# A change to a kernel

A Trainium2 kernel in Tile for eight cores. Each change is traced through the code before it is run; then its result is given, and at the end why.

## The inputs

From the reference program:

~~~python
D_MODEL = 1024
BATCH = 1
SEQ = 256
DEPTH = 2
CHUNK = 64
Q_BLOCK = 128
EPS = 1e-6
A_HEADS = 4
A_DK = 64
A_DV = 2 * A_DK
B_HEADS = 4
B_DH = 64
IDX_HEADS = 8
IDX_DIM = 32
DSA_TOPK_MAX = 256
C_HEADS = 4
C_Q_LORA = 256
C_KV_LORA = 128
C_NOPE = 32
C_ROPE = 16
C_DV = 64
ROPE_THETA = 10000.0
REL_BUCKETS = 32
REL_MAX_DIST = 128
N_GROUPS = 4
EXPERTS_PER_GROUP = 8
N_EXPERTS = N_GROUPS * EXPERTS_PER_GROUP
TOP_K_IN_GROUP = 2
D_EXPERT = 512
MOE_BLOCK = 256
IN_SPLITS = (A_HEADS * 2 * A_DK, A_HEADS * 2 * A_DK, A_HEADS * A_DV,
             B_HEADS * B_DH, B_HEADS * B_DH, B_HEADS * B_DH,
             IDX_HEADS * IDX_DIM, IDX_DIM, IDX_HEADS,
             C_Q_LORA, C_KV_LORA, C_ROPE)
D_IN = sum(IN_SPLITS)
D_MIX = A_HEADS * A_DV + B_HEADS * B_DH + C_HEADS * C_DV
kernel_name = "hymba_style_diff_dsa_mla_hiermoe"
_drawn_inputs = setup_float32
def setup_float32(seed: int = 0) -> dict:
    key = jax.random.key(0)
    ks = jax.random.split(key, 24)
    f32 = jnp.float32
    def nrm(k, shape, scale):
        return jax.random.normal(k, shape, f32) * scale
    def gain(k, shape):
        return 1.0 + 0.02 * jax.random.normal(k, shape, f32)
    return {
        "x": nrm(ks[0], (BATCH, SEQ, D_MODEL), 1.0),
        "w_in": nrm(ks[1], (DEPTH, D_MODEL, D_IN), D_MODEL ** -0.5),
        "w_out": nrm(ks[2], (DEPTH, D_MIX, D_MODEL), D_MIX ** -0.5),
        "norm_mix": gain(ks[3], (DEPTH, D_MODEL)),
        "norm_ffn": gain(ks[4], (DEPTH, D_MODEL)),
        "rel_bias": nrm(ks[5], (REL_BUCKETS, A_HEADS + B_HEADS), 0.5),
        "lam_q1": nrm(ks[6], (DEPTH, A_DK), 0.1),
        "lam_k1": nrm(ks[7], (DEPTH, A_DK), 0.1),
        "lam_q2": nrm(ks[8], (DEPTH, A_DK), 0.1),
        "lam_k2": nrm(ks[9], (DEPTH, A_DK), 0.1),
        "diff_subln": gain(ks[10], (DEPTH, A_DV)),
        "mla_q_norm": gain(ks[11], (DEPTH, C_Q_LORA)),
        "mla_kv_norm": gain(ks[12], (DEPTH, C_KV_LORA)),
        "w_uq": nrm(ks[13], (DEPTH, C_Q_LORA, C_HEADS * (C_NOPE + C_ROPE)), C_Q_LORA ** -0.5),
        "w_ukv": nrm(ks[14], (DEPTH, C_KV_LORA, C_HEADS * (C_NOPE + C_DV)), C_KV_LORA ** -0.5),
        "w_group": nrm(ks[15], (DEPTH, D_MODEL, N_GROUPS), D_MODEL ** -0.5),
        "b_group": nrm(ks[16], (DEPTH, N_GROUPS), 0.01),
        "w_expert": nrm(ks[17], (DEPTH, D_MODEL, N_EXPERTS), D_MODEL ** -0.5),
        "b_expert": nrm(ks[18], (DEPTH, N_EXPERTS), 0.01),
        "w_gate": nrm(ks[19], (DEPTH, N_EXPERTS, D_MODEL, D_EXPERT), D_MODEL ** -0.5),
        "w_up": nrm(ks[20], (DEPTH, N_EXPERTS, D_MODEL, D_EXPERT), D_MODEL ** -0.5),
        "w_down": nrm(ks[21], (DEPTH, N_EXPERTS, D_EXPERT, D_MODEL), D_EXPERT ** -0.5),
        "norm_final": gain(ks[22], (D_MODEL,)),
    }
def setup_float32(seed=0):
    import zlib
    import numpy as np
    out = dict(_drawn_inputs(seed))
    spreads = {}
    factors = {'mla_q_norm': 4.51,
     'mla_kv_norm': 3.78,
     'b_group': 4.081,
     'b_expert': 3.679,
     'norm_final': 8.009,
     'lam_q2': 4.663}
    for name, (base, spread) in spreads.items():
        noise = np.random.default_rng([zlib.crc32(name.encode()), seed]).standard_normal(out[name].shape)
        drawn = base * np.exp(spread * noise) if base else spread * noise
        out[name] = __import__('jax').numpy.asarray(drawn.astype(out[name].dtype))
    for name, factor in factors.items():
        out[name] = (out[name] * factor).astype(out[name].dtype)
    return out
def setup_inputs():
    return {k: jnp.asarray(v).astype(jnp.bfloat16) for k, v in setup_float32(0).items()}
~~~

## The kernel

This version passes the check below. Parts that the changes do not touch are left out, as marked.

~~~python
import math
import numpy as np
import ml_dtypes
from concourse import mybir
import concourse.bass as bass
import concourse.tile as tile
BF = mybir.dt.bfloat16
F32 = mybir.dt.float32
HF = mybir.dt.float16
I32 = mybir.dt.int32
Op = mybir.AluOpType
AF = mybir.ActivationFunctionType
AX = mybir.AxisListType
GROUPS = [list(range(8))]
NEG = -1.0e30
EPS = 1e-6
RING = 14
DEPTH_OUT = 3
def input_shard_spec():
    ax = ("core_a", "core_b", "hbm")
    return {
        "w_gate": (None, ax, None, None),
        "w_up": (None, ax, None, None),
        "w_down": (None, ax, None, None),
    }
def _bucket(rel):
    half, exact = 16, 8
    ret = np.where(rel > 0, half, 0)
    n = np.abs(rel)
    nf = np.maximum(n, 1).astype(np.float32)
    large = exact + (
        np.log(nf / np.float32(exact)).astype(np.float32) / np.float32(math.log(128 / exact)) * np.float32(half - exact)
    ).astype(np.int32)
    large = np.minimum(large, half - 1)
    return ret + np.where(n < exact, n, large)
def _consts():
    p = np.arange(128)
    c = {}
    c["ident"] = np.eye(128)
    c["flip"] = np.eye(128)[::-1]
    c["upper"] = (p[:, None] < p[None, :]).astype(np.float64)
    c["ones"] = np.ones((128, 128))
    r, t = p // 16, p % 16
    m = np.arange(32)
    c["sely"] = ((r[:, None] % 2 == m[None, :] // 16) & (t[:, None] == m[None, :] % 16)).astype(np.float64)
    c["selm"] = (t[:, None] == np.arange(16)[None, :]).astype(np.float64)
    c["iota1"] = np.broadcast_to(np.arange(1, 33), (128, 32))
    off, parts, pos = {}, [], 0
    for k, v in c.items():
        off[k] = (pos, v.shape[1])
        parts.append(v)
        pos += v.shape[1]
    packed = np.concatenate(parts, axis=1).astype(ml_dtypes.bfloat16)
    q = np.arange(256)
    mask = np.where((q[None, :] // 64) <= (q[:, None] // 64), 0.0, NEG).astype(ml_dtypes.bfloat16)
    ang = q[:, None].astype(np.float32) * (10000.0 ** (-np.arange(0, 16, 2, dtype=np.float32) / 16))[None, :]
    cos, sin = np.cos(ang), np.sin(ang)
    rope = np.concatenate([cos, cos, -sin, sin], axis=1).astype(np.float32)
    g = np.arange(128)
    tok = np.stack([32 * (g // 16) + 16 * h + g % 16 for h in range(2)])
    oh = np.zeros((2, 32, 512), dtype=ml_dtypes.bfloat16)
    for h in range(2):
        oh[h, _bucket(np.arange(512) - 255 - 16 * h), np.arange(512)] = 1.0
    return packed, off, oh, mask[tok[:, ::-1]], rope[tok], rope.reshape(2, 128, 32)
def kernel(tc, ins, outs):
    nc = tc.nc
    packed, coff, ohc, maskc, ropeqc, ropekc = _consts()
    dconst = nc.inline_tensor(packed, name="cpack")
    doh = nc.inline_tensor(ohc, name="coh")
    dmask = nc.inline_tensor(maskc, name="cmask")
    dropeq = nc.inline_tensor(ropeqc, name="cropeq")
    dropek = nc.inline_tensor(ropekc, name="cropek")
    emask_np = (np.arange(128)[:, None] // 32 == np.arange(4)[None, :]).astype(np.float32)
    pid = nc.sync.partition_id()
    half, hd = pid % 2, pid // 2
    vpid = nc.vector.partition_id()
    vhalf = vpid % 2
    import contextlib
    with contextlib.ExitStack() as st:
        cst = st.enter_context(tc.sbuf_pool(name="cst", bufs=1))
        wp = st.enter_context(tc.sbuf_pool(name="wp", bufs=1))
        ring = st.enter_context(tc.sbuf_pool(name="ring", bufs=RING))
        wk = st.enter_context(tc.sbuf_pool(name="wk", bufs=1))
        w2 = st.enter_context(tc.sbuf_pool(name="w2", bufs=1))
        psp = st.enter_context(tc.psum_pool(name="psp", bufs=8))
        dr = st.enter_context(tc.tile_pool(name="dr", bufs=1, space=bass.MemoryType.DRAM))
        def bank(shape=(128, 512), dt=F32):
            return psp.tile(list(shape), dt, name="bank", tag="bank")
        dep = mybir.DependencyInfo(mybir.DependencyClass.Sync, mybir.DependencyReason.DATA)
        chain = []
        def chained(out, in_):
            d = nc.sync.dma_start(out=out, in_=in_)
            if len(chain) >= DEPTH_OUT:
                tc.add_manual_dep(d.ins, chain[-DEPTH_OUT].ins.name, dep, reason="pace")
            chain.append(d)
        def plain(o, i):
            nc.sync.dma_start(out=o, in_=i)
        x = ins["x"]
        xt = wk.tile([128, 2, 1024], BF, name="xt", tag="bigx")
        for j in range(2):
            plain(xt[:, j, :], x[0][128 * j : 128 * j + 128, :])
        cb = cst.tile([128, packed.shape[1]], BF, name="cb")
        nc.scalar.dma_start(out=cb[:], in_=dconst[:, :])
        C = {k: cb[:, o : o + n] for k, (o, n) in coff.items()}
        ident = C["ident"]
        gmx = cst.tile([16, 128], BF, name="gmx")
        nc.scalar.dma_start(out=gmx[:], in_=ins["norm_mix"][:, :].flatten().rearrange("(r c) -> r c", c=128))
        mhalf = cst.tile([128, 4], F32, name="mhalf")
        nc.gpsimd.memset(mhalf[:], -0.5)
        warm = cst.tile([128, 1], F32, name="warm")
        nc.scalar.activation(warm[:], mhalf[:, 0:1], AF.Exp)
        wz, wqk, wob, wuq, wukv, wr_b = {}, {}, {}, {}, {}, {}
        def load_attn_weights(l, dma):
            wv = ins["w_in"][l].rearrange("(k p) f -> p k f", p=128)
            wz[l] = wp.tile([128, 8, 888], BF, name="wz", tag="wz")
            wqk[l] = wp.tile([128, 8, 384], BF, name="wqk", tag="wqk")
            dma(wz[l][:, :, 0:296], wv[:, :, 2304:2600])
            dma(wz[l][:, :, 296:696], wv[:, :, 2600:3000])
            dma(wz[l][:, :, 696:824], wv[:, :, bass.ds(hd * 128 + 1024, 128)])
            dma(wqk[l][:, :, 0:128], wv[:, :, bass.ds(hd * 128, 128)])
            dma(wqk[l][:, :, 128:256], wv[:, :, bass.ds(hd * 128 + 512, 128)])
            dma(wqk[l][:, :, 256:320], wv[:, :, bass.ds(hd * 64 + 1536, 64)])
            dma(wqk[l][:, :, 320:384], wv[:, :, bass.ds(hd * 64 + 1792, 64)])
            dma(wz[l][:, :, 824:888], wv[:, :, bass.ds(hd * 64 + 2048, 64)])
            wuq[l] = wp.tile([128, 2, 48], BF, name="wuq", tag="wuq")
            dma(wuq[l][:], ins["w_uq"][l].rearrange("(k p) f -> p k f", p=128)[:, :, bass.ds(hd * 48, 48)])
            wukv[l] = wp.tile([128, 96], BF, name="wukv", tag="wukv")
            dma(wukv[l][:], ins["w_ukv"][l][:, bass.ds(hd * 96, 96)])
        def load_out_weights(l, dma):
            wob[l] = wp.tile([128, 2, 1024], BF, name="wob", tag="wob")
            dma(wob[l][:, 0, :], ins["w_out"][l][bass.ds(hd * 128, 128), :])
            dma(wob[l][0:64, 1, :], ins["w_out"][l][bass.ds(hd * 64 + 512, 64), :])
            dma(wob[l][64:128, 1, :], ins["w_out"][l][bass.ds(hd * 64 + 768, 64), :])
            wr_b[l] = wp.tile([128, 8, 36], BF, name="wrb", tag="wrb")
            dma(wr_b[l][:, :, 0:4], ins["w_group"][l].rearrange("(k p) f -> p k f", p=128))
            dma(wr_b[l][:, :, 4:36], ins["w_expert"][l].rearrange("(k p) f -> p k f", p=128))
        load_attn_weights(0, plain)
        xo = wk.tile([32, 1024], BF, name="xo", tag="xrow")
        plain(xo[:], x[0][bass.ds(pid * 32, 32), :])
        oht = cst.tile([32, 512], BF, name="oht")
        plain(oht[:], doh[bass.ds(half, 1), :, :].rearrange("o p f -> (o p) f"))
        tab = cst.tile([32, 2], BF, name="tab")
        with nc.allow_non_contiguous_dma("tiny table columns"):
            plain(tab[:, 0:1], ins["rel_bias"][:, bass.ds(hd, 1)])
            plain(tab[:, 1:2], ins["rel_bias"][:, bass.ds(hd + 4, 1)])
        maskt = cst.tile([128, 256], BF, name="maskt")
        plain(maskt[:], dmask[bass.ds(half, 1), :, :].rearrange("o p f -> (o p) f"))
        gst = cst.tile([32, 128], BF, name="gst")
        def rows(name, r0, n):
            src = ins[name]
            flat = src[:, :].flatten() if len(src.shape) == 2 else src[:]
            plain(gst[r0 : r0 + n, :], flat.rearrange("(r c) -> r c", c=128))
        rows("mla_q_norm", 26, 4)
        rows("mla_kv_norm", 30, 2)
        rows("norm_ffn", 0, 16)
        rows("norm_final", 16, 8)
        rows("diff_subln", 24, 2)
        ropeq = cst.tile([128, 32], F32, name="ropeq")
        plain(ropeq[:], dropeq[bass.ds(half, 1), :, :].rearrange("o p f -> (o p) f"))
        ropek = cst.tile([128, 2, 32], F32, name="ropek")
        plain(ropek[:], dropek[:, :, :].rearrange("j p f -> p j f"))
        lamt = wk.tile([128, 4, 128], BF, name="lamt", tag="hh")
        for i, n in enumerate(("lam_q1", "lam_k1", "lam_q2", "lam_k2")):
            plain(lamt[:, i, :], ins[n][:, :].flatten().partition_broadcast(128))
        rbias = cst.tile([32, 2, 36], BF, name="rbias")
        for l in range(2):
            plain(rbias[:, l, 0:4], ins["b_group"][l].partition_broadcast(32))
            plain(rbias[:, l, 4:36], ins["b_expert"][l].partition_broadcast(32))
        identh = cst.tile([128, 128], HF, name="identh")
        nc.gpsimd.tensor_copy(identh[:], ident)
        gTm = cst.tile([128, 16], F32, name="gTm")
# ... lines 172 to 175 left out
        hT = wk.tile([128, 256, 8], HF, name="hT", tag="hT")
        junk = wk.tile([128, 2, 1024], BF, name="junk", tag="ypart")
        tps = []
        for j in range(2):
            ssx = wk.tile([128, 1], F32, name=f"ssx{j}")
# ... lines 181 to 184 left out
            rx = wk.tile([128, 1], F32, name=f"rx{j}")
            nc.gpsimd.tensor_scalar(rx[:], ssx[:], EPS, 0.0, Op.add, Op.add)
            rx2 = wk.tile([128, 1], F32, name=f"rx2{j}")
            nc.gpsimd.tensor_tensor(rx2[:], rx[:], mhalf[:, 0:1], Op.pow)
            dgx = wk.tile([128, 128], HF, name=f"dgx{j}")
            nc.vector.tensor_scalar(dgx[:], identh[:], rx2[:], 0.0, Op.mult, Op.add)
            for q4 in range(2):
                tp = bank((128, 4, 128))
                for k in range(4):
                    nc.tensor.matmul(tp[:, k, :], lhsT=xt[:, j, 512 * q4 + 128 * k : 512 * q4 + 128 * k + 128], rhs=dgx[:], start=True, stop=True)
                nd = 4 if q4 == 0 else 2
                ks = slice(4 * q4, 4 * q4 + nd)
                nc.vector.tensor_tensor(
                    hT[:, 128 * j : 128 * j + 128, ks].rearrange("p t k -> p k t"),
                    tp[:, 0:nd, :],
                    g_mix[0][:, ks].unsqueeze(2).to_broadcast([128, nd, 128]),
                    Op.mult,
                )
                for k in range(nd, 4):
                    kk = 4 * q4 + k
                    nc.scalar.activation(hT[:, 128 * j : 128 * j + 128, kk], tp[:, k, :], AF.Identity, scale=g_mix[0][:, kk : kk + 1])
        xT = wk.tile([128, 8, 32], F32, name="xT0")
        tpo = bank((128, 8, 32), BF)
        for k in range(8):
            nc.tensor.transpose(tpo[:, k, :], xo[:, 128 * k : 128 * k + 128], ident[0:32, 0:32])
        nc.scalar.copy(xT[:], tpo[:])
        gT = cst.tile([128, 32], F32, name="gT")
        gps = bank((128, 32), BF)
        nc.tensor.transpose(gps[:, :], gst[:, :], ident[0:32, 0:32])
        nc.vector.tensor_copy(gT[:], gps[:, :])
        g_ffn = [gT[:, 8 * l : 8 + 8 * l] for l in range(2)]
# ... lines 216 to 218 left out
        iota1f = cst.tile([128, 32], F32, name="iota1f")
        nc.gpsimd.tensor_copy(iota1f[:], C["iota1"])
        onesf = cst.tile([128, 128], F32, name="onesf")
        nc.gpsimd.memset(onesf[:], 1.0)
        iota32 = cst.tile([32, 32], F32, name="iota32")
        nc.gpsimd.tensor_scalar(iota32[:], C["iota1"][0:32, :], -1.0, 0.0, Op.add, Op.add)
        identf = cst.tile([128, 128], F32, name="identf")
        nc.gpsimd.tensor_copy(identf[:], ident)
        oneh = cst.tile([128, 1], HF, name="oneh")
        nc.gpsimd.memset(oneh[:], 1.0)
        lam_init = [0.8 - 0.6 * math.exp(-0.3 * l) for l in range(2)]
        nlam = cst.tile([128, 2], F32, name="nlam")
        g_sub = cst.tile([128, 2], F32, name="g_sub")
        lp = wk.tile([128, 2, 128], F32, name="lp", tag="xgf")
        ls = cst.tile([128, 2, 2], F32, name="ls")
        nc.gpsimd.tensor_tensor(lp[:, 0, :], lamt[:, 0, :], lamt[:, 1, :], Op.mult)
        nc.gpsimd.tensor_tensor(lp[:, 1, :], lamt[:, 2, :], lamt[:, 3, :], Op.mult)
        nc.vector.tensor_reduce(ls[:], lp[:].rearrange("p a (l d) -> p a l d", l=2), AX.X, Op.add)
        le = cst.tile([128, 2, 2], F32, name="le")
        nc.scalar.activation(le[:], ls[:], AF.Exp)
        ld = cst.tile([128, 2], F32, name="ld")
# ... lines 240 to 243 left out
        rbf = cst.tile([32, 2, 36], F32, name="rbf")
        nc.gpsimd.tensor_copy(rbf[:], rbias[:])
        qsc = 48.0 ** -0.5
        bp = bank((2, 512))
        nc.tensor.matmul(bp[:, :], lhsT=tab[:], rhs=oht[:], start=True, stop=True)
        bvt = cst.tile([2, 512], BF, name="bvt")
        nc.vector.tensor_copy(bvt[:], bp[:, :])
        scr = dr.tile([2, 512], BF, name="scr")
        nc.sync.dma_start(out=scr[:, :], in_=bvt[:])
        biasT = cst.tile([128, 2, 256], BF, name="biasT")
        for i in range(2):
            v = scr[i, 16:272]
            v = bass.AP(v.tensor, v.offset, [[32, 8], [1, 16], [1, 256]])
            nc.sync.dma_start(out=biasT[:, i, :], in_=v)
        biasA = cst.tile([128, 256], BF, name="biasA")
        nc.gpsimd.tensor_tensor(biasA[:], biasT[:, 0, :], maskt[:], Op.add)
        wexp = {}
        def load_expert(l, kind, e):
            t = ring.tile([128, 4096], BF, name="we", tag="we")
            wexp[(l, kind, e)] = t
            k = 4 if kind == "w_down" else 8
            src = ins[kind][l, e].rearrange("(k p) f -> p (k f)" if False else "(k p) f -> p k f", p=128)
            v = t[:].rearrange("p (k f) -> p k f", k=k)
            hk = k // 2
            chained(v[:, 0:hk, :], src[:, 0:hk, :])
            chained(v[:, hk:k, :], src[:, hk:k, :])
# ... lines 270 to 275 left out
        def softmax_rows(ps, pname):
            nm = w2.tile([128, 1], F32, name=pname + "nm")
            nc.vector.tensor_reduce(nm[:], ps, AX.X, Op.max, negate=True)
            pe = w2.tile([128, 256], HF, name=pname + "pe")
            sm = w2.tile([128, 1], F32, name=pname + "sm")
            nc.scalar.activation(pe[:], ps, AF.Exp, bias=nm[:], accum_out=sm[:])
            rs = w2.tile([128, 1], F32, name=pname + "rs")
            nc.vector.reciprocal(rs[:], sm[:])
            return pe, rs
        def transpose_p(src, name):
            tps = bank((128, 2, 128), HF)
            for j in range(2):
                nc.tensor.transpose(tps[:, j, :], src[:, 128 * j : 128 * j + 128], identh[:])
            o = w2.tile([128, 2, 128], HF, name=name)
            return tps, o
        def attention(l, hT):
            hk = [hT[:, :, k] for k in range(8)]
            hq = wk.tile([128, 8, 8, 16], HF, name="hq", tag="th")
            hv = hT[:].rearrange("p (r u) k -> p r u k", u=32)
            nc.vector.tensor_copy(hq[:, 0:4].rearrange("p k r t -> p r t k"), hv[:, :, bass.ds(vhalf * 16, 16), 0:4])
            nc.vector.tensor_copy(hq[:, 4:8].rearrange("p k r t -> p r t k"), hv[:, :, bass.ds(vhalf * 16, 16), 4:8])
            hql = [hq[:, k, :, :].rearrange("p r t -> p (r t)") for k in range(8)]
            wik4 = wk.tile([128, 8, 4, 32], BF, name="wik4", tag="xsel")
            nc.scalar.copy(wik4[:], wz[l][:, :, 256:288].unsqueeze(2).to_broadcast([128, 8, 4, 32]))
            wkr = wk.tile([128, 8, 16], BF, name="wkr", tag="wkr")
            nc.gpsimd.tensor_copy(wkr[:, :, 0:8], wz[l][:, :, 688:696])
            nc.gpsimd.tensor_copy(wkr[:, :, 8:16], wz[l][:, :, 680:688])
            wuqg = wk.tile([128, 2, 64], HF, name="wuqg", tag="wuqg")
# ... lines 304 to 307 left out
            wukvg = wk.tile([128, 96], HF, name="wukvg", tag="wukvg")
# ... lines 309 to 312 left out
            ikT = wk.tile([128, 256], HF, name="ikT", tag="ikT")
# ... lines 314 to 317 left out
            iw = wk.tile([128, 8], F32, name="iw", tag="iw")
# ... lines 319 to 323 left out
            iqT = wk.tile([128, 2, 128], HF, name="iqT", tag="iqT")
            nc.vector.tensor_copy(iqT[:], ps_iq[:])
            dg = wk.tile([128, 4, 128], HF, name="dg", tag="ysl")
            for i, h in enumerate((0, 4, 2, 6)):
                nc.gpsimd.tensor_scalar(dg[:, i, :], ident, iw[:, h : h + 1], 0.0, Op.mult, Op.add)
            rl = wk.tile([128, 4, 2, 256], HF, name="rl", tag="yq")
            for h in range(4):
                pd = bank((128, 2, 256))
                for tt in range(2):
                    nc.tensor.matmul(pd[:, tt, :], lhsT=iqT[32 * h : 32 * h + 32, tt, :], rhs=ikT[32 * h : 32 * h + 32, :], start=True, stop=True, tile_position=(32 * h, 0))
                if h % 2 == 0:
                    nc.scalar.activation(rl[:, h], pd[:], AF.Relu)
# ... lines 336 to 344 left out
            cT = wk.tile([128, 4, 128], HF, name="cT", tag="cT")
            nc.scalar.copy(cT[:].rearrange("p a b -> p (a b)"), ps_c[:, :])
            csq = wk.tile([128, 4, 128], HF, name="csq", tag="csq")
            nc.scalar.activation(csq[:, 0:2, :], ps_c[:, 0:256], AF.Square, scale=1.0 / 16.0)
            nc.scalar.activation(csq[:, 2:4, :], ps_c[:, 256:512], AF.Square, scale=128.0 ** -0.5)
            psc = bank((128, 256))
            nc.tensor.matmul(psc[:, :], lhsT=C["flip"], rhs=maskt[:], start=True, stop=False)
            n = 0
            for h in (1, 0, 3, 2):
                for tt in range(2):
                    lt = dg[:, h + tt, :] if h % 2 == 0 else identh[:]
                    n += 1
                    nc.tensor.matmul(psc[:, :], lhsT=lt, rhs=rl[:, h, tt, :], start=False, stop=n == 8)
            vv = wk.tile([128, 2, 192], HF, name="vv", tag="vv")
            pvs = []
            for j in range(2):
# ... lines 361 to 367 left out
                pvs.append(pv)
            pc = bank((128, 264))
            for f in range(2):
                nc.tensor.matmul(pc[:, 256:257], lhsT=csq[:, f, :], rhs=oneh[:, 0:1], start=f == 0, stop=f == 1)
            for j in range(2):
                nc.tensor.matmul(pc[:, 257 + j : 258 + j], lhsT=csq[:, 2 + j, :], rhs=oneh[:, 0:1], start=True, stop=True)
            for f in range(2):
                nc.tensor.matmul(pc[:, 0:64], lhsT=cT[:, f, :], rhs=wuqg[:, f, :], start=f == 0, stop=f == 1)
            for j in range(2):
                nc.tensor.matmul(pc[:, 64 + 96 * j : 160 + 96 * j], lhsT=cT[:, 2 + j, :], rhs=wukvg[:], start=True, stop=True)
            sc = [wk.tile([128, 256], F32, name=f"sc{i}", tag=f"sc{i}") for i in range(2)]
            m8 = wk.tile([128, 8, 8], F32, name="m8", tag="m8")
            state = [psc[:, :], 0]
            def rounds(n):
                for _ in range(n):
                    cur, r = state
                    nc.vector.max(m8[:, r, :], cur)
                    nc.vector.match_replace(sc[r % 2][:], m8[:, r, :], cur, -3.0e38)
                    state[0], state[1] = sc[r % 2][:], r + 1
            rounds(1)
            ce = wk.tile([128, 4], F32, name="ce", tag="ce")
            nc.vector.tensor_scalar(ce[:, 0:3], pc[:, 256:259], EPS, 0.0, Op.add, Op.add)
            cr = wk.tile([128, 4], F32, name="cr", tag="cr")
            nc.gpsimd.tensor_tensor(cr[:, 0:3], ce[:, 0:3], mhalf[:, 0:3], Op.pow)
            kq = wk.tile([128, 2, 48], HF, name="kq", tag="kq")
            rk = w2.tile([128, 2, 32], F32, name="rk")
            for j in range(2):
                nc.scalar.copy(vv[:, j, :], pvs[j][:, 16:208])
                nc.vector.tensor_tensor(rk[:, j, 0:16], pvs[j][:, 0:16], ropek[:, j, 0:16], Op.mult)
                nc.vector.tensor_tensor(rk[:, j, 16:32], pvs[j][:, 208:224], ropek[:, j, 16:32], Op.mult)
            nc.gpsimd.tensor_tensor(kq[:, :, 32:48], rk[:, :, 0:16], rk[:, :, 16:32], Op.add)
            ps_k = bank((128, 256))
            for k in range(8):
                nc.tensor.matmul(ps_k[:, :], lhsT=wqk[l][:, k, 128:256], rhs=hk[k], start=k == 0, stop=k == 7)
            kAT = wk.tile([128, 256], HF, name="kAT", tag="kAT")
# ... lines 403 to 406 left out
            qAT = wk.tile([128, 128], HF, name="qAT", tag="qAT")
            nc.scalar.activation(qAT[:], ps_q[:], AF.Identity, scale=0.125)
            plA = []
            for m in range(2):
                pl = bank((128, 256))
                nc.tensor.matmul(pl[:, :], lhsT=C["flip"], rhs=biasA[:], start=True, stop=False)
                nc.tensor.matmul(pl[:, :], lhsT=qAT[64 * m : 64 * m + 64, :], rhs=kAT[64 * m : 64 * m + 64, :], start=False, stop=True, tile_position=(64 * m, 0))
                plA.append(pl)
            rounds(1)
            qq = wk.tile([128, 48], HF, name="qq", tag="qq")
            vC = wk.tile([128, 2, 64], HF, name="vC", tag="vC")
            rq = w2.tile([128, 32], F32, name="rq")
            nc.vector.scalar_tensor_tensor(rq[:], pc[:, 32:64], cr[:, 0:1], ropeq[:], Op.mult, Op.mult)
            nc.scalar.activation(qq[:, 0:32], pc[:, 0:32], AF.Identity, scale=cr[:, 0:1])
            nc.gpsimd.tensor_tensor(qq[:, 32:48], rq[:, 0:16], rq[:, 16:32], Op.add)
            for j in range(2):
                nc.scalar.activation(kq[:, j, 0:32], pc[:, 64 + 96 * j : 96 + 96 * j], AF.Identity, scale=cr[:, 1 + j : 2 + j])
            tpk = bank((128, 3, 128), HF)
            for j in range(2):
                nc.tensor.transpose(tpk[0:48, 1 + j, :], kq[:, j, :], identh[:])
            nc.tensor.transpose(tpk[0:48, 0, :], qq[:], identh[:])
            qkT = wk.tile([48, 3, 128], HF, name="qkT", tag="qkT")
            nc.scalar.copy(qkT[:], tpk[0:48])
            rounds(1)
            nmA = [w2.tile([128, 1], F32, name=f"nmA{m}") for m in range(2)]
            peA = [w2.tile([128, 256], HF, name=f"peA{m}") for m in range(2)]
            smA = w2.tile([128, 2], F32, name="smA")
            for m in range(2):
                nc.vector.tensor_reduce(nmA[m][:], plA[m][:, :], AX.X, Op.max, negate=True)
                nc.scalar.activation(peA[m][:], plA[m][:, :], AF.Exp, bias=nmA[m][:], accum_out=smA[:, m : m + 1])
            for j in range(2):
                nc.scalar.activation(vC[:, j, :], pc[:, 96 + 96 * j : 160 + 96 * j], AF.Identity, scale=cr[:, 1 + j : 2 + j])
            plc = bank((128, 256))
            nc.tensor.matmul(plc[:, :], lhsT=C["flip"], rhs=maskt[:], start=True, stop=False)
            nc.tensor.matmul(plc[:, :], lhsT=qkT[:, 0, :], rhs=qkT[:, 1:3, :].rearrange("p a b -> p (a b)"), start=False, stop=True)
            ps_bk = bank((64, 256))
            for k in range(8):
# ... lines 444 to 448 left out
            rsA = w2.tile([128, 2], F32, name="rsA")
            nc.vector.reciprocal(rsA[:], smA[:])
            nmC = w2.tile([128, 1], F32, name="nmC")
            nc.vector.tensor_reduce(nmC[:], plc[:, :], AX.X, Op.max, negate=True)
            c1 = w2.tile([128, 1], F32, name="c1")
            nc.vector.tensor_tensor(c1[:], rsA[:, 1:2], nlam[:, l : l + 1], Op.mult)
            peC = w2.tile([128, 256], HF, name="peC")
            smC = w2.tile([128, 1], F32, name="smC")
            nc.scalar.activation(peC[:], plc[:, :], AF.Exp, bias=nmC[:], accum_out=smC[:])
            t1 = w2.tile([128, 256], HF, name="t1")
            nc.gpsimd.tensor_scalar(t1[:], peA[1][:], c1[:], 0.0, Op.mult, Op.add)
            kBT = wk.tile([64, 256], HF, name="kBT", tag="kBT")
            nc.scalar.copy(kBT[:], ps_bk[:])
            qBT = wk.tile([64, 128], HF, name="qBT", tag="qBT")
            nc.scalar.activation(qBT[:], ps_bq[:], AF.Identity, scale=0.125)
            rounds(1)
            aw = wk.tile([128, 256], HF, name="aw", tag="aw")
            nc.vector.scalar_tensor_tensor(aw[:], peA[0][:], rsA[:, 0:1], t1[:], Op.mult, Op.add)
            rsC = w2.tile([128, 1], F32, name="rsC")
            nc.vector.reciprocal(rsC[:], smC[:])
            pCn = wk.tile([128, 256], HF, name="pCn", tag="pCn")
# ... lines 470 to 475 left out
            an = w2.tile([128, 1], F32, name="an")
            jk3 = w2.tile([128, 128], HF, name="jk2")
            nc.scalar.activation(jk3[:], po[:], AF.Square, scale=128.0 ** -0.5, accum_out=an[:])
            an2 = w2.tile([128, 1], F32, name="an2")
            nc.gpsimd.tensor_scalar(an2[:], an[:], EPS, 0.0, Op.add, Op.add)
            an3 = w2.tile([128, 1], F32, name="an3")
# ... lines 482 to 487 left out
            plb = bank((128, 256))
            nc.tensor.matmul(plb[:, :], lhsT=C["flip"], rhs=biasT[:, 1, :], start=True, stop=False)
            nc.tensor.matmul(plb[:, :], lhsT=qBT[:], rhs=kBT[:], start=False, stop=False)
            oA = wk.tile([128, 128], HF, name="oA", tag="oA")
            nc.scalar.activation(oA[:], po[:], AF.Identity, scale=an3[:])
            mixA = wk.tile([128, 128], HF, name="mixA", tag="mixA")
# ... lines 494 to 496 left out
            mixB = wk.tile([128, 128], HF, name="mixB", tag="mixB")
            nc.scalar.copy(mixB[64:128, :], pbc[64:128, :])
            rounds(3)
            selb = wk.tile([128, 256], BF, name="selb", tag="selb")
            nc.vector.tensor_scalar(selb[:], state[0], -2.0e38, NEG, Op.is_gt, Op.mult)
            nc.tensor.matmul(plb[:, :], lhsT=ident, rhs=selb[:], start=False, stop=True)
            pB, rB = softmax_rows(plb[:, :], "B")
            pBn = wk.tile([128, 256], HF, name="pBn", tag="pBn")
            nc.vector.tensor_scalar(pBn[:], pB[:], rB[:], 0.0, Op.mult, Op.add)
            pys = [bank() for _ in range(2)]
            for f in range(2):
                nc.tensor.matmul(pys[f][:, :], lhsT=mixA[:], rhs=wob[l][:, 0, 512 * f : 512 * f + 512], start=True, stop=False)
            tps, bTT = transpose_p(pBn[:], "pBT")
            nc.vector.tensor_copy(bTT[:, 0, :], tps[:, 0, :])
# ... lines 511 to 514 left out
            yp = wk.tile([128, 1024], HF, name="yp", tag="t2")
            for f in range(2):
                nc.tensor.matmul(pys[f][:, :], lhsT=mixB[:], rhs=wob[l][:, 1, 512 * f : 512 * f + 512], start=False, stop=True)
                (nc.scalar.copy if f == 0 else nc.vector.tensor_copy)(yp[:, 512 * f : 512 * f + 512], pys[f][:, :])
            yr = wk.tile([128, 1024], HF, name="yr", tag="yr")
            with tc.collective(replica_groups=GROUPS, shared_outs=[yr[:]], sems=1) as cc:
                (rv,) = cc.sems
                inc = cc.remote_dma_broadcast_einops(yr[:], yp[:], remote_sem=rv, rearrange="R (S t) f -> S (R t) f")
                cc.wait_inc(rv, inc, acquire=[yr[:]])
            return yr
        def moe(l, yr, xT):
            wrf = wk.tile([128, 8, 36], F32, name="wrf", tag="wrf")
            nc.gpsimd.tensor_copy(wrf[:], wr_b[l][:])
            px = bank((128, 8, 32))
            for k in range(8):
                nc.tensor.matmul(px[:, k, :], lhsT=yr[:, 128 * k : 128 * k + 128], rhs=C["sely"], start=True, stop=True)
            x2 = wk.tile([128, 8, 32], F32, name=f"x2_{l}")
            nc.vector.tensor_tensor(x2[:], px[:], xT[:], Op.add)
            xg = wk.tile([128, 8, 32], F32, name="xgf", tag="xgf")
            nc.vector.tensor_tensor(xg[:], x2[:], g_ffn[l].unsqueeze(2).to_broadcast([128, 8, 32]), Op.mult)
            xgb = wk.tile([128, 8, 32], BF, name="xgb", tag="xgb")
            nc.scalar.copy(xgb[:], xg[:])
            sq = wk.tile([128, 8, 32], BF, name="sq", tag="sq")
# ... lines 538 to 541 left out
            xrow = wk.tile([32, 1024], BF, name="xrow", tag="xrow")
            nc.vector.tensor_copy(xrow[:, 0:512], prow[:, 0:512])
            nc.scalar.copy(xrow[:, 512:1024], prow[:, 512:1024])
            xa = wk.tile([128, 2, 1024], BF, name="xa", tag="bigx")
            with tc.collective(replica_groups=GROUPS, shared_outs=[xa[:]], sems=1) as cc:
                (rv,) = cc.sems
                inc = cc.remote_dma_broadcast_einops(xa[:], xrow[:], remote_sem=rv, repeat="R (h t) f -> S (R t) h f", sizes={"h": 2})
# ... lines 549 to 552 left out
            G = wk.tile([32, 33], F32, name="G", tag="G")
            ms = w2.tile([32, 1], F32, name="ms")
# ... lines 555 to 559 left out
            lg = wk.tile([32, 48], F32, name="lg", tag="lg")
            nc.gpsimd.memset(lg[:, 36:40], -3.0e38)
            nc.vector.scalar_tensor_tensor(lg[:, 0:36], pr2[:, 0:36], G[:, 32:33], rbf[:, l, :], Op.mult, Op.add)
            gl8 = wk.tile([32, 8], F32, name="gl8", tag="gl8")
            nc.gpsimd.memset(gl8[:, 4:8], -3.0e38)
            nc.vector.tensor_copy(gl8[:, 0:4], lg[:, 0:4])
            gm = wk.tile([32, 8], F32, name="gm", tag="gm")
            gi = wk.tile([32, 8], mybir.dt.uint32, name="gi", tag="gi")
            nc.vector.max(gm[:], gl8[:])
            nc.vector.max_index(gi[:], gm[:], gl8[:])
            gne = wk.tile([32, 4], F32, name="gne", tag="gne")
            nc.vector.tensor_tensor(gne[:], gi[:, 0:1].to_broadcast([32, 4]), iota32[:, 0:4], Op.not_equal)
            ngm = wk.tile([32, 1], F32, name="ngm", tag="ngm")
            nc.vector.tensor_scalar(ngm[:], gm[:, 0:1], -1.0, 0.0, Op.mult, Op.add)
            ge = wk.tile([32, 4], F32, name="ge", tag="ge")
            gs = wk.tile([32, 1], F32, name="gs", tag="gs")
            nc.scalar.activation(ge[:], lg[:, 0:4], AF.Exp, bias=ngm[:], accum_out=gs[:])
            el = wk.tile([32, 4, 8], F32, name="el", tag="el")
            nc.vector.scalar_tensor_tensor(el[:], gne[:].unsqueeze(2).to_broadcast([32, 4, 8]), -1.0e30, lg[:, 4:36].rearrange("p (g e) -> p g e", g=4), Op.mult, Op.add)
            em = wk.tile([32, 8], F32, name="em", tag="em")
            ei = wk.tile([32, 8], mybir.dt.uint32, name="ei", tag="ei")
            elf = el[:].rearrange("p g e -> p (g e)")
            nc.vector.max(em[:], elf)
            e2 = wk.tile([32, 1], F32, name="e2", tag="e2")
            nc.scalar.activation(e2[:], em[:, 0:1], AF.Exp, bias=em[:, 1:2], scale=-1.0)
            nc.vector.max_index(ei[:], em[:], elf)
            o1 = wk.tile([32, 32], F32, name="o1", tag="o1")
            nc.vector.tensor_tensor(o1[:], ei[:, 0:1].to_broadcast([32, 32]), iota32[:], Op.is_equal)
            o2 = wk.tile([32, 32], F32, name="o2", tag="o2")
            nc.vector.tensor_tensor(o2[:], ei[:, 1:2].to_broadcast([32, 32]), iota32[:], Op.is_equal)
            dn = wk.tile([32, 1], F32, name="dn", tag="dn")
            nc.vector.scalar_tensor_tensor(dn[:], e2[:], 1.0, gs[:], Op.add, Op.mult)
            o3 = wk.tile([32, 32], F32, name="o3", tag="o3")
            nc.vector.scalar_tensor_tensor(o3[:], o2[:], e2[:], o1[:], Op.mult, Op.add)
            g1 = wk.tile([32, 1], F32, name="g1", tag="g1")
            nc.vector.reciprocal(g1[:], dn[:])
            nc.vector.tensor_scalar(G[:, 0:32], o3[:], g1[:], 0.0, Op.mult, Op.add)
            GA = wk.tile([128, 2, 33], F32, name="GA", tag="GA")
            with tc.collective(replica_groups=GROUPS, shared_outs=[GA[:]], sems=1) as cc:
                (rv,) = cc.sems
                inc = cc.remote_dma_broadcast_einops(GA[:], G[:], remote_sem=rv, repeat="R (h t) f -> S (R t) h f", sizes={"h": 2})
                cc.wait_inc(rv, inc, acquire=[GA[:]])
            mk = wk.tile([128, 2, 4], BF, name="mk", tag="mk")
            nc.vector.tensor_scalar(mk[:], GA[:, :, bass.ds(vpid * 4, 4)], 0.0, 0.0, Op.is_gt, Op.add)
            gmy = wk.tile([128, 2, 4], F32, name="gmy", tag="gmy")
            nc.vector.tensor_copy(gmy[:], GA[:, :, bass.ds(vpid * 4, 4)])
            rhl = wk.tile([128, 2, 2], BF, name="rhl", tag="rhl")
            nc.vector.tensor_copy(rhl[:, :, 0:1], GA[:, :, 32:33])
            nc.vector.tensor_tensor(rhl[:, :, 1:2], GA[:, :, 32:33], rhl[:, :, 0:1], Op.subtract)
            prk = bank((128, 16))
            nc.tensor.matmul(prk[:, 0:4], lhsT=C["upper"], rhs=mk[:, 0, :], start=True, stop=True)
            nc.tensor.matmul(prk[:, 4:8], lhsT=C["ones"], rhs=mk[:, 0, :], start=True, stop=False)
            nc.tensor.matmul(prk[:, 4:8], lhsT=C["upper"], rhs=mk[:, 1, :], start=False, stop=True)
            nc.tensor.matmul(prk[:, 8:12], lhsT=C["ones"], rhs=mk[:, 0, :], start=True, stop=False)
            nc.tensor.matmul(prk[:, 8:12], lhsT=C["ones"], rhs=mk[:, 1, :], start=False, stop=True)
            rm = wk.tile([128, 8], F32, name="rm", tag="rm")
            nc.vector.scalar_tensor_tensor(rm[:], prk[:, 0:8], 1.0, mk[:].rearrange("p j e -> p (j e)"), Op.add, Op.mult)
            cmax = wk.tile([128, 1], I32, name="cmax", tag="cmax")
            nc.vector.tensor_reduce(cmax[:], prk[:, 8:12], AX.X, Op.max)
            ypart = wk.tile([128, 2, 1024], BF, name="ypart", tag="ypart")
            def moe_round(first):
                D = wk.tile([128, 8, 32], BF, name="D", tag="D")
                nc.vector.tensor_tensor(D[:], iota1f[:].unsqueeze(1).to_broadcast([128, 8, 32]), rm[:].unsqueeze(2).to_broadcast([128, 8, 32]), Op.is_equal)
                Dv = D[:].rearrange("p (j e) s -> p j (e s)", j=2)
                DG = wk.tile([128, 8, 32], BF, name="DG", tag="DG")
                nc.vector.tensor_tensor(DG[:], D[:], gmy[:].rearrange("p j e -> p (j e)").unsqueeze(2).to_broadcast([128, 8, 32]), Op.mult)
                DGv = DG[:].rearrange("p (j e) s -> p j (e s)", j=2)
                xs = [bank((128, 4, 128)) for _ in range(2)]
# ... lines 628 to 630 left out
                xsel = wk.tile([128, 8, 128], BF, name="xsel", tag="xsel")
# ... lines 632 to 636 left out
                rs = wk.tile([128, 1], F32, name="rslot", tag="rslot")
                nc.vector.tensor_reduce(rs[:], prs[:, :], AX.X, Op.add)
                rsh = wk.tile([128, 1], F32, name="rsh", tag="rsh")
                nc.vector.tensor_scalar(rsh[:], rs[:], 0.5, 0.0, Op.mult, Op.add)
                rs2 = wk.tile([128, 1], F32, name="rs2", tag="rs2")
# ... lines 642 to 645 left out
                DT = wk.tile([128, 2, 128], BF, name="DT", tag="DT")
# ... lines 647 to 652 left out
                th = wk.tile([128, 512], F32, name="th", tag="th")
                nc.scalar.activation(th[:], pg[:, :], AF.Tanh, scale=rsh[:])
                t2 = wk.tile([128, 512], F32, name="t2", tag="t2")
                nc.vector.scalar_tensor_tensor(t2[:], th[:], 1.0, pg[:, :], Op.add, Op.mult)
                hh = wk.tile([128, 512], BF, name="hh", tag="hh")
# ... lines 658 to 661 left out
                hTm = wk.tile([128, 4, 128], BF, name="hTm", tag="hTm")
                nc.vector.tensor_copy(hTm[:, 0:2, :], thp[:, 0:2, :])
                nc.scalar.copy(hTm[:, 2:4, :], thp[:, 2:4, :])
                ysl = wk.tile([128, 1024], BF, name="ysl", tag="ysl")
# ... lines 666 to 686 left out
            yq = wk.tile([128, 2, 1024], BF, name="yq", tag="yq")
# ... lines 688 to 695 left out
            x3 = wk.tile([128, 8, 32], F32, name=f"x3_{l}")
            nc.vector.tensor_tensor(x3[:], px[:], x2[:], Op.add)
            return x3
        def rstd_rows(xv):
            sq = wk.tile([128, 8, 32], BF, name="sq3", tag="sq")
            nc.scalar.activation(sq[:], xv[:], AF.Square)
            pr = bank((32, 4))
            for k in range(8):
                nc.tensor.matmul(pr[:, 0:1], lhsT=sq[:, k, :], rhs=C["ones"][:, 0:1], start=k == 0, stop=k == 7)
            ms = w2.tile([32, 1], F32, name="ms")
            nc.vector.tensor_scalar(ms[:], pr[:, 0:1], 1.0 / 1024.0, EPS, Op.mult, Op.add)
            r = w2.tile([32, 1], F32, name="rr")
            nc.gpsimd.tensor_tensor(r[:], ms[:], mhalf[0:32, 0:1], Op.pow)
            return r
# ... lines 710 to 718 left out
        dgr = wk.tile([32, 32], F32, name="dgr")
# ... lines 720 to 722 left out
        xg = wk.tile([128, 8, 32], F32, name="xgf", tag="xgf")
        nc.vector.tensor_tensor(xg[:], x3[:], g_mix[1].unsqueeze(2).to_broadcast([128, 8, 32]), Op.mult)
        ho = wk.tile([128, 32, 8], HF, name="ho")
        nc.vector.tensor_tensor(ho[:].rearrange("p t k -> p k t"), xg[:], pbr[:, :].unsqueeze(1).to_broadcast([128, 8, 32]), Op.mult)
        hT1 = wk.tile([128, 256, 8], HF, name="hT1", tag="hT")
# ... lines 728 to 734 left out
        xg = wk.tile([128, 8, 32], F32, name="xgf", tag="xgf")
        nc.vector.tensor_tensor(xg[:], x5[:], g_fin.unsqueeze(2).to_broadcast([128, 8, 32]), Op.mult)
        r = rstd_rows(x5)
        orow = wk.tile([32, 1024], BF, name="orow")
# ... lines 739 to 746 left out
        oa = wk.tile([128, 2, 1024], BF, name="oa", tag="bigx")
# ... lines 748 to 756 left out
~~~

## The check

Each version is built for the chip and then run in the instruction-level simulator with its race detector on. The run must end, and the outputs must be finite and agree with the reference within bounds. A version can fail by a data race, a semaphore race, a deadlock, NaN or inf, wrong values, a read of memory that it has not written, or a refusal by the build. The simulator fills memory that was never written with NaN and refuses most reads of bytes that still belong to an earlier tile. Tile gives a tile its slot at its first write; tiles of one tag take their slots in the order in which the code first writes them, while other ready work may be reordered; a deadlock over slots is found when the kernel is built. The race detector takes semaphore waits and drains, with what follows from them, as order. Queue order serves between TensorE's matmuls and transposes, except in the row-tile case below; on another engine it does not order a compute instruction's write after an earlier compute instruction's read, whatever the distance. It also counts as data races, when nothing orders them, two engines on one PSUM bank and 32-partition quadrant, reads included; two matmuls from different row tiles of one tiling mode into one bank and quadrant; and two Pool instructions in which different Q7 cores both read or both write the same 16 partitions, the cores being counted from each operand's start partition. A wait on an engine's compute instruction covers its earlier compute instructions. Most reads of SBUF or PSUM bytes last written under another tensor's name are refused, padding included.

## Change 1, to the kernel above

~~~diff
--- before.py
+++ after.py
@@ -50,7 +50,6 @@
         off[k] = (pos, v.shape[1])
         parts.append(v)
         pos += v.shape[1]
-    packed = np.concatenate(parts, axis=1).astype(ml_dtypes.bfloat16)
     q = np.arange(256)
     mask = np.where((q[None, :] // 64) <= (q[:, None] // 64), 0.0, NEG).astype(ml_dtypes.bfloat16)
     ang = q[:, None].astype(np.float32) * (10000.0 ** (-np.arange(0, 16, 2, dtype=np.float32) / 16))[None, :]
@@ -58,19 +57,19 @@
     rope = np.concatenate([cos, cos, -sin, sin], axis=1).astype(np.float32)
     g = np.arange(128)
     tok = np.stack([32 * (g // 16) + 16 * h + g % 16 for h in range(2)])
-    oh = np.zeros((2, 32, 512), dtype=ml_dtypes.bfloat16)
+    hc = np.zeros((2, 128, 768), dtype=ml_dtypes.bfloat16)
+    hc[:, :, 0:256] = mask[tok[:, ::-1]]
     for h in range(2):
-        oh[h, _bucket(np.arange(512) - 255 - 16 * h), np.arange(512)] = 1.0
-    return packed, off, oh, mask[tok[:, ::-1]], rope[tok], rope.reshape(2, 128, 32)
+        hc[h, _bucket(np.arange(512) - 255 - 16 * h), 256 + np.arange(512)] = 1.0
+    hc = np.concatenate([hc.view(np.float32), rope[tok]], axis=2)
+    ropek = rope.reshape(2, 128, 32).transpose(1, 0, 2).reshape(128, 64)
+    packed = np.concatenate([v.astype(ml_dtypes.bfloat16) for v in parts], axis=1)
+    return np.concatenate([packed.view(np.float32), ropek], axis=1), off, hc
 def kernel(tc, ins, outs):
     nc = tc.nc
-    packed, coff, ohc, maskc, ropeqc, ropekc = _consts()
+    packed, coff, hconst = _consts()
     dconst = nc.inline_tensor(packed, name="cpack")
-    doh = nc.inline_tensor(ohc, name="coh")
-    dmask = nc.inline_tensor(maskc, name="cmask")
-    dropeq = nc.inline_tensor(ropeqc, name="cropeq")
-    dropek = nc.inline_tensor(ropekc, name="cropek")
-    emask_np = (np.arange(128)[:, None] // 32 == np.arange(4)[None, :]).astype(np.float32)
+    dhalf = nc.inline_tensor(hconst, name="chalf")
     pid = nc.sync.partition_id()
     half, hd = pid % 2, pid // 2
     vpid = nc.vector.partition_id()
@@ -99,10 +98,12 @@
         xt = wk.tile([128, 2, 1024], BF, name="xt", tag="bigx")
         for j in range(2):
             plain(xt[:, j, :], x[0][128 * j : 128 * j + 128, :])
-        cb = cst.tile([128, packed.shape[1]], BF, name="cb")
-        nc.scalar.dma_start(out=cb[:], in_=dconst[:, :])
+        cf = cst.tile([128, packed.shape[1]], F32, name="cf")
+        nc.scalar.dma_start(out=cf[:], in_=dconst[:, :])
+        cb = cf[:].bitcast(BF)
         C = {k: cb[:, o : o + n] for k, (o, n) in coff.items()}
         ident = C["ident"]
+        ropek = cf[:, packed.shape[1] - 64 :].rearrange("p (j f) -> p j f", j=2)
         gmx = cst.tile([16, 128], BF, name="gmx")
         nc.scalar.dma_start(out=gmx[:], in_=ins["norm_mix"][:, :].flatten().rearrange("(r c) -> r c", c=128))
         mhalf = cst.tile([128, 4], F32, name="mhalf")
@@ -135,37 +136,33 @@
             dma(wr_b[l][:, :, 0:4], ins["w_group"][l].rearrange("(k p) f -> p k f", p=128))
             dma(wr_b[l][:, :, 4:36], ins["w_expert"][l].rearrange("(k p) f -> p k f", p=128))
         load_attn_weights(0, plain)
+        tab = cst.tile([32, 2], BF, name="tab")
+        with nc.allow_non_contiguous_dma("tiny table columns"):
+            plain(tab[:].unsqueeze(2), ins["rel_bias"][:, :].rearrange("b (g h) -> b g h", g=2)[:, :, bass.ds(hd, 1)])
+        hc = cst.tile([128, 416], F32, name="hc")
+        plain(hc[:], dhalf[bass.ds(half, 1), :, :].rearrange("o p f -> (o p) f"))
+        maskt = hc[:, 0:128].bitcast(BF)
+        oht = hc[0:32, 128:384].bitcast(BF)
+        ropeq = hc[:, 384:416]
         xo = wk.tile([32, 1024], BF, name="xo", tag="xrow")
         plain(xo[:], x[0][bass.ds(pid * 32, 32), :])
-        oht = cst.tile([32, 512], BF, name="oht")
-        plain(oht[:], doh[bass.ds(half, 1), :, :].rearrange("o p f -> (o p) f"))
-        tab = cst.tile([32, 2], BF, name="tab")
-        with nc.allow_non_contiguous_dma("tiny table columns"):
-            plain(tab[:, 0:1], ins["rel_bias"][:, bass.ds(hd, 1)])
-            plain(tab[:, 1:2], ins["rel_bias"][:, bass.ds(hd + 4, 1)])
-        maskt = cst.tile([128, 256], BF, name="maskt")
-        plain(maskt[:], dmask[bass.ds(half, 1), :, :].rearrange("o p f -> (o p) f"))
         gst = cst.tile([32, 128], BF, name="gst")
+        lamt = wk.tile([128, 4, 128], BF, name="lamt", tag="hh")
+        rbias = cst.tile([32, 2, 36], BF, name="rbias")
         def rows(name, r0, n):
             src = ins[name]
             flat = src[:, :].flatten() if len(src.shape) == 2 else src[:]
-            plain(gst[r0 : r0 + n, :], flat.rearrange("(r c) -> r c", c=128))
-        rows("mla_q_norm", 26, 4)
-        rows("mla_kv_norm", 30, 2)
-        rows("norm_ffn", 0, 16)
-        rows("norm_final", 16, 8)
-        rows("diff_subln", 24, 2)
-        ropeq = cst.tile([128, 32], F32, name="ropeq")
-        plain(ropeq[:], dropeq[bass.ds(half, 1), :, :].rearrange("o p f -> (o p) f"))
-        ropek = cst.tile([128, 2, 32], F32, name="ropek")
-        plain(ropek[:], dropek[:, :, :].rearrange("j p f -> p j f"))
-        lamt = wk.tile([128, 4, 128], BF, name="lamt", tag="hh")
-        for i, n in enumerate(("lam_q1", "lam_k1", "lam_q2", "lam_k2")):
-            plain(lamt[:, i, :], ins[n][:, :].flatten().partition_broadcast(128))
-        rbias = cst.tile([32, 2, 36], BF, name="rbias")
-        for l in range(2):
-            plain(rbias[:, l, 0:4], ins["b_group"][l].partition_broadcast(32))
-            plain(rbias[:, l, 4:36], ins["b_expert"][l].partition_broadcast(32))
+            nc.gpsimd.dma_start(out=gst[r0 : r0 + n, :], in_=flat.rearrange("(r c) -> r c", c=128))
+        def small_loads():
+            rows("mla_q_norm", 26, 4)
+            rows("mla_kv_norm", 30, 2)
+            rows("norm_ffn", 0, 16)
+            rows("norm_final", 16, 8)
+            rows("diff_subln", 24, 2)
+            for i, n in enumerate(("lam_q1", "lam_k1", "lam_q2", "lam_k2")):
+                nc.gpsimd.dma_start(out=lamt[:, i, :], in_=ins[n][:, :].flatten().partition_broadcast(128))
+            nc.gpsimd.dma_start(out=rbias[:, :, 0:4], in_=ins["b_group"][:, :].partition_broadcast(32))
+            nc.gpsimd.dma_start(out=rbias[:, :, 4:36], in_=ins["b_expert"][:, :].partition_broadcast(32))
         identh = cst.tile([128, 128], HF, name="identh")
         nc.gpsimd.tensor_copy(identh[:], ident)
         gTm = cst.tile([128, 16], F32, name="gTm")
@@ -203,6 +200,7 @@
                 for k in range(nd, 4):
                     kk = 4 * q4 + k
                     nc.scalar.activation(hT[:, 128 * j : 128 * j + 128, kk], tp[:, k, :], AF.Identity, scale=g_mix[0][:, kk : kk + 1])
+        small_loads()
         xT = wk.tile([128, 8, 32], F32, name="xT0")
         tpo = bank((128, 8, 32), BF)
         for k in range(8):
@@ -245,7 +243,7 @@
         nc.gpsimd.tensor_copy(rbf[:], rbias[:])
         qsc = 48.0 ** -0.5
         bp = bank((2, 512))
-        nc.tensor.matmul(bp[:, :], lhsT=tab[:], rhs=oht[:], start=True, stop=True)
+        nc.tensor.matmul(bp[:, :], lhsT=tab[:], rhs=oht, start=True, stop=True)
         bvt = cst.tile([2, 512], BF, name="bvt")
         nc.vector.tensor_copy(bvt[:], bp[:, :])
         scr = dr.tile([2, 512], BF, name="scr")
@@ -256,7 +254,7 @@
             v = bass.AP(v.tensor, v.offset, [[32, 8], [1, 16], [1, 256]])
             nc.sync.dma_start(out=biasT[:, i, :], in_=v)
         biasA = cst.tile([128, 256], BF, name="biasA")
-        nc.gpsimd.tensor_tensor(biasA[:], biasT[:, 0, :], maskt[:], Op.add)
+        nc.gpsimd.tensor_tensor(biasA[:], biasT[:, 0, :], maskt, Op.add)
         wexp = {}
         def load_expert(l, kind, e):
             t = ring.tile([128, 4096], BF, name="we", tag="we")
@@ -348,7 +346,7 @@
             nc.scalar.activation(csq[:, 0:2, :], ps_c[:, 0:256], AF.Square, scale=1.0 / 16.0)
             nc.scalar.activation(csq[:, 2:4, :], ps_c[:, 256:512], AF.Square, scale=128.0 ** -0.5)
             psc = bank((128, 256))
-            nc.tensor.matmul(psc[:, :], lhsT=C["flip"], rhs=maskt[:], start=True, stop=False)
+            nc.tensor.matmul(psc[:, :], lhsT=C["flip"], rhs=maskt, start=True, stop=False)
             n = 0
             for h in (1, 0, 3, 2):
                 for tt in range(2):
@@ -416,7 +414,7 @@
             qq = wk.tile([128, 48], HF, name="qq", tag="qq")
             vC = wk.tile([128, 2, 64], HF, name="vC", tag="vC")
             rq = w2.tile([128, 32], F32, name="rq")
-            nc.vector.scalar_tensor_tensor(rq[:], pc[:, 32:64], cr[:, 0:1], ropeq[:], Op.mult, Op.mult)
+            nc.vector.scalar_tensor_tensor(rq[:], pc[:, 32:64], cr[:, 0:1], ropeq, Op.mult, Op.mult)
             nc.scalar.activation(qq[:, 0:32], pc[:, 0:32], AF.Identity, scale=cr[:, 0:1])
             nc.gpsimd.tensor_tensor(qq[:, 32:48], rq[:, 0:16], rq[:, 16:32], Op.add)
             for j in range(2):
@@ -437,7 +435,7 @@
             for j in range(2):
                 nc.scalar.activation(vC[:, j, :], pc[:, 96 + 96 * j : 160 + 96 * j], AF.Identity, scale=cr[:, 1 + j : 2 + j])
             plc = bank((128, 256))
-            nc.tensor.matmul(plc[:, :], lhsT=C["flip"], rhs=maskt[:], start=True, stop=False)
+            nc.tensor.matmul(plc[:, :], lhsT=C["flip"], rhs=maskt, start=True, stop=False)
             nc.tensor.matmul(plc[:, :], lhsT=qkT[:, 0, :], rhs=qkT[:, 1:3, :].rearrange("p a b -> p (a b)"), start=False, stop=True)
             ps_bk = bank((64, 256))
             for k in range(8):
~~~

### Trace

1. The hunks in diff order.
   - `_consts` builds `packed` with a per-part `astype`, views it as float32 and appends `ropek`. One-hot, mask and query rope go into one array `hc`. It returns three values.
   - `kernel` has two inline tensors instead of five, and `emask_np` is dropped.
   - Tile `cb` becomes F32 tile `cf` plus a BF bitcast. `ropek` becomes a view of `cf`.
   - `tab` is loaded by one DMA. A new tile `hc` carries views `maskt`, `oht`, `ropeq`. `xo` is loaded later.
   - `gst`, `lamt` (tag `hh`) and `rbias` loads go to the Pool queue inside `small_loads`, and the two layers' bias loads merge.
   - `small_loads()` is called after the `hT` loop.
   - Five reads lose their `[:]`: `oht`, `maskt` three times, `ropeq`.

2. Widths of `packed`. The parts are ident 128, flip 128, upper 128, ones 128, sely 32, selm 16, iota1 32. Offsets are 0, 128, 256, 384, 512, 544, 560, ending at 592 bf16 columns. That is 1184 bytes, so the float32 view has 296 columns, and with 64 rope columns `packed.shape[1]` = 360. Could `view(np.float32)` fail on memory order? `iota1` is a broadcast with a zero row stride, so its `astype` may come out column-major. `np.concatenate` lets C order win when operands disagree, and ident is C-ordered, so the result has a contiguous last axis. The view is legal.

3. Contents of `ropek`. `rope` is [256, 32]. `reshape(2, 128, 32).transpose(1, 0, 2).reshape(128, 64)` puts row 128j+p, column f at [p, 32j+f]. On chip, `cf[:, 360 - 64 :]` starts at column 296, exactly after `packed`, and `"p (j f) -> p j f", j=2` gives [p, j, f] = rope[128j+p, f]. The removed DMA, `"j p f -> p j f"`, put the same values there. For p=0, j=1, f=31 both give rope[128, 31].

4. Contents of `hc`. The bf16 array is (2, 128, 768). The mask goes to columns 0:256. For h=0, index 0 the bucket argument is -255, giving row 15 at column 256. The last index, 511, has argument 256, giving bucket 31 at column 767. All buckets are below 32. The float32 view has 384 columns, and the 32 of `rope[tok]` make 416, matching `cst.tile([128, 416], F32)`. `maskt` is float columns 0:128, i.e. bf16 0:256. `oht` is 128:384 on partitions 0–31, i.e. bf16 256:768, 512 wide. `ropeq` is 384:416. Every boundary agrees.

5. Could the float32 packaging spoil bits? Each DMA is F32 to F32, so nothing casts. Pairs such as (1.0, 0) form a float32 subnormal or an ordinary number, and NEG in bf16 does not have an all-ones exponent, so no packed word is NaN or inf. numpy concatenation of equal dtypes copies words. A byte copy preserves the halves, in little-endian order on both sides.

6. Bitcast views as operands. `cb = cf[:].bitcast(BF)` is [128, 720], and `C[k]` slices up to column 592, so the rope halves are never named through `C`. All readers see the dtype as before: `C["flip"]` BF with `maskt` BF in the matmuls, `tab` and `oht` both BF on partitions 0–31, Pool `biasT` plus `maskt` in SBUF. `ropeq` is F32 SBUF next to `pc` in PSUM, so only one tensor input is in PSUM. Each starts on a multiple of its element size, which is the alignment rule the Trainium skill's SBUF page states. A bitcast renames no bytes: the tile underneath remains `cf` or `hc`, and one DMA writes each completely before the readers. Nothing writes either tile again, so no write-after-read arises.

7. Does any reader keep an old form? `ropek[:, j, 0:16]` on [128, 2, 32] works on a view. `C["iota1"][0:32, :]` was already a slice of a view. `emask_np` has no printed reader; left-out lines cannot be checked, and they are marked as untouched.

8. `tab`. The source `rel_bias` is [32, 8], rearranged with g=2 to [32, 2, 4], and sliced to [32, 2, 1] at `hd`. Element [b, g] is column 4g+hd: `hd` and `hd + 4`, as before. The destination `tab[:].unsqueeze(2)` is [32, 2, 1]. For hd=3 the columns are 3 and 7, inside 8. The non-contiguous permission still encloses it.

9. The Pool-queue loads. Is `gst` complete before `nc.tensor.transpose(gps[:, :], gst[:, :], ...)`? Rows written are 26–29, 30–31, 0–15, 16–23, 24–25: all 32. Sources give 512/128=4, 256/128=2, 2048/128=16, 1024/128=8, 256/128=2 rows. `small_loads()` stands before `gps`, before the `lp` products that read `lamt`, and before `rbf`'s copy of `rbias`, so the tracing sees writers first and the waits follow. Left-out lines 172–184 sit before the call; they would have to read `gst`, `lamt` or `rbias` to matter. The layer-0 gains there come from `gmx`, which stays on the scalar queue, so the printed lines suggest no early read.

10. Are these DMAs legal from Pool? The DMA page of the Trainium skill ties only transpose to HWDGE; these are plain, bf16 to bf16, in SBUF. `rbias[:, :, 0:4]` is [32, 2, 4], and `b_group[:, :]` [2, 4] broadcast over 32 partitions is [32, 2, 4]; the other is [32, 2, 32] into columns 4:36. Together they cover 36 columns for both layers. A two-dimensional `partition_broadcast` is new here, where earlier uses were one-dimensional; prepending a zero-step dimension fits either rank.

11. Ordering and slots. Can the Pool queue cycle? Ahead of the loads are the memset of `mhalf`, then `identh`, `rx` and `rx2`, which need the `cf` DMA, the sums of `xt` and `mhalf`; none needs `gst`, `lamt` or `rbias`. The eleven loads have no producer on chip. `lamt` remains the first tile of tag `hh` written, since `hh` itself comes only in `moe_round` (partly left out). `xo` moves but stays first of tag `xrow`, ahead of `xrow` in `moe`. PSUM `bank` order is unchanged: `tp`, `tpo`, `gps`, `bp`. No semaphore is touched by hand; removed DMAs take their generated waits along with them.

12. Space. The removed tiles per partition are 1184 + 1024 + 512 + 128 + 256 = 3104 bytes; the new ones are 1440 + 1664 = 3104. No growth.

13. Weighing. No printed line produces a wrong value, missing writer or cycle. The riskiest new access is the read of `oht` and `maskt` through bitcast slices of `hc`, closed by `plain(hc[:], dhalf[bass.ds(half, 1), :, :]...)`, which fills all 416 columns. Remaining doubt lies with the builder over the two-dimensional broadcast, or an unseen use of `emask_np`, both ending as a build refusal. The forecast is a pass.

Verdict before the run: it passes the check (chance of passing: 87 in 100).

### Result

The version passed the check.

## Why change 1 passed

A near version produced NaN or inf:

~~~text
concourse.bass_interp.WorkerFailure: Worker process crashed during simulation: 1 (exit code 1), 2 (exit code 1), 3 (exit code 1), 4 (exit code 1), 5 (exit code 1), 6 (exit code 1), 7 (exit code 1), 8 (exit code 1)
Worker 1 raised bass_rust.NonfiniteError: cpack has 72 nan elements, 0.078125%
(The other workers' errors are in this exception's `raised`, and on stderr.)
~~~

From that version to this one:

~~~diff
--- before.py
+++ after.py
@@ -58,13 +58,12 @@
     g = np.arange(128)
     tok = np.stack([32 * (g // 16) + 16 * h + g % 16 for h in range(2)])
-    hc = np.zeros((2, 128, 832), dtype=ml_dtypes.bfloat16)
+    hc = np.zeros((2, 128, 768), dtype=ml_dtypes.bfloat16)
     hc[:, :, 0:256] = mask[tok[:, ::-1]]
-    hc[:, :, 256:320] = np.ascontiguousarray(rope[tok]).view(ml_dtypes.bfloat16)
     for h in range(2):
-        hc[h, _bucket(np.arange(512) - 255 - 16 * h), 320 + np.arange(512)] = 1.0
-    ropek = np.ascontiguousarray(rope.reshape(2, 128, 32).transpose(1, 0, 2)).reshape(128, 64)
-    off["ropek"] = (pos, 128)
-    parts = [v.astype(ml_dtypes.bfloat16) for v in parts] + [ropek.view(ml_dtypes.bfloat16)]
-    return np.concatenate(parts, axis=1), off, hc
+        hc[h, _bucket(np.arange(512) - 255 - 16 * h), 256 + np.arange(512)] = 1.0
+    hc = np.concatenate([hc.view(np.float32), rope[tok]], axis=2)
+    ropek = rope.reshape(2, 128, 32).transpose(1, 0, 2).reshape(128, 64)
+    packed = np.concatenate([v.astype(ml_dtypes.bfloat16) for v in parts], axis=1)
+    return np.concatenate([packed.view(np.float32), ropek], axis=1), off, hc
 def kernel(tc, ins, outs):
     nc = tc.nc
@@ -100,9 +99,10 @@
         for j in range(2):
             plain(xt[:, j, :], x[0][128 * j : 128 * j + 128, :])
-        cb = cst.tile([128, packed.shape[1]], BF, name="cb")
-        nc.scalar.dma_start(out=cb[:], in_=dconst[:, :])
+        cf = cst.tile([128, packed.shape[1]], F32, name="cf")
+        nc.scalar.dma_start(out=cf[:], in_=dconst[:, :])
+        cb = cf[:].bitcast(BF)
         C = {k: cb[:, o : o + n] for k, (o, n) in coff.items()}
         ident = C["ident"]
-        ropek = C["ropek"].bitcast(F32).rearrange("p (j f) -> p j f", j=2)
+        ropek = cf[:, packed.shape[1] - 64 :].rearrange("p (j f) -> p j f", j=2)
         gmx = cst.tile([16, 128], BF, name="gmx")
         nc.scalar.dma_start(out=gmx[:], in_=ins["norm_mix"][:, :].flatten().rearrange("(r c) -> r c", c=128))
@@ -140,9 +140,9 @@
         with nc.allow_non_contiguous_dma("tiny table columns"):
             plain(tab[:].unsqueeze(2), ins["rel_bias"][:, :].rearrange("b (g h) -> b g h", g=2)[:, :, bass.ds(hd, 1)])
-        hc = cst.tile([128, 832], BF, name="hc")
+        hc = cst.tile([128, 416], F32, name="hc")
         plain(hc[:], dhalf[bass.ds(half, 1), :, :].rearrange("o p f -> (o p) f"))
-        maskt = hc[:, 0:256]
-        ropeq = hc[:, 256:320].bitcast(F32)
-        oht = hc[0:32, 320:832]
+        maskt = hc[:, 0:128].bitcast(BF)
+        oht = hc[0:32, 128:384].bitcast(BF)
+        ropeq = hc[:, 384:416]
         xo = wk.tile([32, 1024], BF, name="xo", tag="xrow")
         plain(xo[:], x[0][bass.ds(pid * 32, 32), :])
~~~

The place most easily broken is the packing of float32 rope tables and bf16 constants into one inline tensor. The message sets the rule: the run stops when an inline tensor holds a NaN in the dtype of the view through which it is read, here the bf16 of `dconst[:, :]`, which has no bitcast.

In the near version `ropek.view(ml_dtypes.bfloat16)` put each float32 into `cpack` as two bf16 words, in a bf16 tensor of 592 + 128 = 720 columns. A low half is arbitrary mantissa bits, so it can have an all-ones exponent. The message fits: 128 × 720 = 92160 elements, and 72 of them are 0.078125%.

This version reverses the view: `np.concatenate([packed.view(np.float32), ropek], axis=1)`. The rope stays float32, and a bf16 pair read as float32 takes its exponent from the high half. That half is 0, a whole number up to 32, or in `hc` also `NEG`; none has an all-ones exponent. So every word is finite. `cf` is F32, and `C` slices the bitcast only below column 592, so no operand reads rope words as bf16.

The near version's `chalf` held `rope[tok]` the same way; likely it has the same fault, but the message names only `cpack`. A bytewise copy would keep the bits, so the near fault is probably the checker's alone (not run).

On a chip. No chip run of this version is shown, and a pass in the simulator leaves that open.

The trace in hindsight. The forecast was right. Step 5 decided it: it asked whether packed words could be NaN, and closed that by the exponent of the bf16 values and by DMAs that do not cast. Step 6 added that the rope halves "are never named through `C`", which the column count confirms. Recounted, 592, 720, 360, 416, eleven loads and 3104 bytes all hold. Step 2's view after concatenation, and step 13's doubts over the two-dimensional `partition_broadcast` and an unseen use of `emask_np`, are settled by the pass. Steps 7 and 9 rested partly on left-out lines, and step 11 on the partly omitted `moe_round`.

To carry over. When constants of two dtypes share one inline tensor, read every word in the dtype of each view through which a DMA or an instruction reads it: float32 values cut into bf16 halves can be NaN, while bf16 pairs viewed as float32 are finite if each high half is.
